# A change to a kernel

A Trainium2 kernel in Tile. Each change is traced through the code before it is run; then its result is given, and at the end why.

## The inputs

From the reference program:

~~~python
D_MODEL = 1024
BATCH = 1
SEQ = 256
DEPTH = 2
HEAD_DIM = 64
N_HEADS = D_MODEL // HEAD_DIM
N_KV_HEADS = 4
GROUP = N_HEADS // N_KV_HEADS
ROPE_THETA = 10000.0
RMS_EPS = 1e-6
NEG_INF = -1e30
POS_INF = 1e30
IDX_HEADS = 8
IDX_DIM = HEAD_DIM
DSA_TOPK = 256
DSA_Q_BLOCK = 128
CMP_LEN = 32
CMP_STRIDE = 16
CMP_HIDDEN = 256
SLC_LEN = 64
SLC_TOPN = 16
WINDOW = 512
NSA_Q_BLOCK = 64
N_NSA_BRANCH = 3
D_FF = 256 * ((8 * D_MODEL // 3 + 255) // 256)
N_EXPERTS = 8
TOP_K_EXPERTS = 2
D_FF_EXPERT = 7 * D_MODEL // 2
N_A_LAYERS = max(1, DEPTH // 2)
N_B_LAYERS = DEPTH - N_A_LAYERS
N_DENSE_LAYERS = (DEPTH + 1) // 2
N_MOE_LAYERS = DEPTH // 2
A_WIDTHS = (N_HEADS * HEAD_DIM, N_KV_HEADS * HEAD_DIM, N_KV_HEADS * HEAD_DIM, IDX_HEADS * IDX_DIM, IDX_DIM, IDX_HEADS)
A_IN = sum(A_WIDTHS)
B_IN = N_HEADS * HEAD_DIM + N_NSA_BRANCH * N_HEADS
KV_WIDTH = 2 * N_NSA_BRANCH * N_KV_HEADS * HEAD_DIM
kernel_name = 'yoco_dsa_nsa_adaln_moe_trunk'
F32 = jnp.float32
~~~

The reference program's inputs, by name, type and shape:

~~~text
x: float32 [1, 256, 1024]
c: float32 [1, 1024]
positions: int32 [1, 256]
attn_gain: float32 [2, 1024]
ffn_gain: float32 [2, 1024]
w_ada: float32 [2, 1024, 6144]
b_ada: float32 [2, 6144]
a_w_in: float32 [1, 1024, 2120]
a_w_out: float32 [1, 1024, 1024]
b_w_q: float32 [1, 1024, 1072]
b_w_out: float32 [1, 1024, 1024]
kv_gain: float32 [1024]
w_kv_ada: float32 [1024, 2048]
b_kv_ada: float32 [2048]
w_kv: float32 [1024, 1536]
cmp_pe_k: float32 [32, 64]
cmp_w1_k: float32 [2048, 256]
cmp_w2_k: float32 [256, 64]
cmp_pe_v: float32 [32, 64]
cmp_w1_v: float32 [2048, 256]
cmp_w2_v: float32 [256, 64]
ffn_w_gate: float32 [1, 1024, 2816]
ffn_w_up: float32 [1, 1024, 2816]
ffn_w_down: float32 [1, 2816, 1024]
moe_w_router: float32 [1, 1024, 8]
moe_w_gate: float32 [1, 8, 1024, 3584]
moe_w_up: float32 [1, 8, 1024, 3584]
moe_w_down: float32 [1, 8, 3584, 1024]
final_gain: float32 [1024]
~~~

## The kernel

This version passes the check below. Parts that the changes do not touch are left out, as marked.

~~~python
from contextlib import ExitStack
import numpy as np
import concourse.bass as bass
import concourse.tile as tile
from concourse import mybir
from concourse.masks import make_identity
from concourse._compat import with_exitstack
F32 = mybir.dt.float32
F32R = mybir.dt.float32r
BF16 = mybir.dt.bfloat16
I32 = mybir.dt.int32
U32 = mybir.dt.uint32
AF = mybir.ActivationFunctionType
ALU = mybir.AluOpType
AX = mybir.AxisListType
PSUM = bass.MemoryType.PSUM
D = 1024
SEQ = 256
NT = 2
NH = 16
NKV = 4
GRP = 4
HD = 64
IDXH = 8
TOPK = 64
NCMP = 15
DFF = 2816
NE = 8
DFFE = 3584
EPS = 1e-6
NEG = -1e30
SENT = -3e38
INV_FREQ = np.array([
# ... lines 34 to 39 left out
def trunk(ctx: ExitStack, tc: tile.TileContext, I, out, dbg=None):
    nc = tc.nc
    V, S, G, T = nc.vector, nc.scalar, nc.gpsimd, nc.tensor
    dbg = dbg or {}
    def dump(name, ap):
        if name in dbg:
            nc.sync.dma_start(dbg[name], ap)
    const = ctx.enter_context(tc.tile_pool(name="const", bufs=1))
    small = ctx.enter_context(tc.tile_pool(name="small", bufs=3))
    psum = ctx.enter_context(tc.tile_pool(name="ps", bufs=1, space=PSUM))
    hlp = ctx.enter_context(tc.tile_pool(name="hl", bufs=4))
    rawp = ctx.enter_context(tc.tile_pool(name="raw", bufs=8))
    xrp = ctx.enter_context(tc.tile_pool(name="xr", bufs=1))
    phA = ctx.enter_context(ExitStack())
    vec = phA.enter_context(tc.tile_pool(name="vec", bufs=1))
    up = phA.enter_context(tc.tile_pool(name="up", bufs=1))
    stAda = ExitStack()
    adap = stAda.enter_context(tc.tile_pool(name="ada", bufs=1))
    once, ring = [], [lambda: rawp.tile([128, 2048], F32, name="raw")]
    def raw_tile():
        if once:
            return once.pop(0)()
        ring.append(ring.pop(0))
        return ring[-1]()
    def ps_mm():
        return psum.tile([128, 512], F32, name="mm", bufs=4)
    def ps_tp():
        return psum.tile([128, 512], F32, name="tp", bufs=2)
    def ps_y():
        return psum.tile([128, 512], F32, name="y", bufs=2)
    ccol = const.tile([128, 8], F32, name="ccol")
    nc.sync.dma_start(ccol, I["c"].rearrange("o (p j) -> (o p) j", j=8))
    cact = const.tile([128, 8], F32, name="cact")
    S.activation(cact, ccol, AF.Silu)
    identF = const.tile([128, 128], F32, name="identF")
    make_identity(nc, identF)
    identB = const.tile([128, 128], BF16, name="identB")
    make_identity(nc, identB)
    onesF = const.tile([128, 128], F32, name="onesF")
    G.memset(onesF, 1.0)
    cz = const.tile([128, 8, 32], F32, name="cz")
    G.memset(cz, 0.0)
    V.tensor_copy(cz[:, :, 0], cact)
    halves = const.tile([128, 2], F32, name="halves")
# ... lines 84 to 86 left out
    h = const.tile([128, NT, D], F32, name="h")
    x_src = I["x"].rearrange("o (t p) d -> p (o t) d", p=128)
    vrow = adap.tile([40, 128], F32, name="vrow")
# ... lines 90 to 92 left out
    brow = adap.tile([112, 128], F32, name="brow")
    nc.scalar.dma_start(brow[0:96], I["b_ada"].rearrange("l (k p) -> (l k) p", p=128))
    nc.scalar.dma_start(brow[96:112], I["b_kv_ada"].rearrange("(k p) -> k p", p=128))
    prow = const.tile([2, 128], I32, name="prow")
    nc.scalar.dma_start(prow, I["positions"].rearrange("o (t p) -> (o t) p", p=128))
    invb = const.tile([128, 32], F32, name="invb")
    inv = I["inv_freq"]
    nc.scalar.dma_start(invb, bass.AP(tensor=inv.tensor, offset=inv.offset, ap=[[0, 128], [1, 32]]))
    cb = const.tile([128, 256], F32, name="cb")
# ... lines 102 to 104 left out
    cbB = const.tile([128, 256], BF16, name="cbB")
    V.tensor_copy(cbB, cb)
    tp = ps_tp()
    T.transpose(tp[:, 0:40], vrow, identF[:40, :40])
    gcol = const.tile([128, 40], F32, name="gcol")
    V.tensor_copy(gcol, tp[:, 0:40])
    tp = ps_tp()
    T.transpose(tp[:, 0:112], brow, identF[:112, :112])
    bcol = const.tile([128, 112], F32, name="bcol")
    V.tensor_copy(bcol, tp[:, 0:112])
    act, wait = [cact], []
    def zero_of(dep):
        zero = small.tile([128, 1], F32, name="hold", bufs=6)
        V.tensor_scalar(zero.bitcast(I32), dep.bitcast(I32), 0, None, op0=ALU.bitwise_and)
        return zero
    def hold(*zeros):
        wait.extend(zeros)
    def hold_ada(dep):
        act[0] = small.tile([128, 8], F32, name="act", bufs=2)
        V.tensor_scalar(act[0], cact, zero_of(dep), None, op0=ALU.add)
    def ada(pool, w, col):
        acc = pool.tile([128, 1024], F32, name="acc", bufs=2)
# ... lines 127 to 137 left out
    def cols(acc, n):
        p = ps_tp()
        for k in range(n // 128):
            T.matmul(p[:, k:k + 1], acc[:, k * 128:(k + 1) * 128], onesF[:, 0:1], start=True, stop=True)
        return p[:, 0:n // 128]
    def as_shift(dst, p, b0):
        V.tensor_tensor(dst, p, b0, op=ALU.add)
    def as_scale(dst, p, b0, g):
        V.scalar_tensor_tensor(dst, p, 1.0, b0, op0=ALU.add, op1=ALU.add)
        V.tensor_tensor(dst, dst, g, op=ALU.mult)
    def to_cols(dst, b0, gain=None):
        def end(acc):
            p = cols(acc, 1024)
            if gain is None:
                as_shift(dst, p, bcol[:, b0:b0 + 8])
            else:
                as_scale(dst, p, bcol[:, b0:b0 + 8], gcol[:, gain:gain + 8])
        return end
    def bias_rows(name, l, col, pool):
        dst = pool.tile([128, D], F32, name=name)
        b = I["b_ada"]
        nc.sync.dma_start(dst, bass.AP(tensor=b.tensor, offset=b.offset + l * 6 * D + col, ap=[[0, 128], [1, D]]))
        return dst
    def to_rows(dst):
        def end(acc):
            for n in range(2):
                c = slice(n * 512, (n + 1) * 512)
                p = ps_tp()
                T.matmul(p, onesF, acc[:, c], start=True, stop=True)
                V.tensor_tensor(dst[:, c], dst[:, c], p, op=ALU.add)
        return end
    ada_jobs = []
    def ada_job(pool, w, col, end):
        def steps():
            for acc in ada(pool, w, col):
                yield
            end(acc)
        ada_jobs.append(steps())
    def fill(n=1):
        while n > 0 and ada_jobs:
            try:
                next(ada_jobs[0])
                n -= 1
            except StopIteration:
                ada_jobs.pop(0)
    def ada_row(pool, w, col, end, bufs):
        wv = w.rearrange("(p j) n -> p j n", j=8)
        for n in range(2):
# ... lines 186 to 193 left out
            row = pool.tile([128, 512], F32, name="srow", bufs=bufs)
            S.copy(row, p)
            end(row, n)
    def row_to_cols(dst, b0, gain=None):
        def end(row, n):
            ns = slice(n * 4, n * 4 + 4)
            b = bcol[:, b0 + n * 4:b0 + n * 4 + 4]
            p = cols(row, 512)
            if gain is None:
                as_shift(dst[:, ns], p, b)
            else:
                as_scale(dst[:, ns], p, b, gcol[:, gain + n * 4:gain + n * 4 + 4])
        return end
    def row_to_rows(dst):
        def end(row, n):
            p = ps_tp()
            T.matmul(p, onesF, row, start=True, stop=True)
            c = slice(n * 512, (n + 1) * 512)
            V.tensor_tensor(dst[:, c], dst[:, c], p, op=ALU.add)
        return end
    def ada_pe(pool, w, col, end, bufs=2):
        ada_jobs.append(ada_row(pool, w, col, end, bufs))
    def drain(left=0):
        while len(ada_jobs) > left:
            fill()
    def column(name):
        return const.tile([128, 8], F32, name=name)
    stats = []
    def new_stats(after=None):
        zero = small.tile([128, 1], F32, name="zero", bufs=2)
        if after is None:
            G.memset(zero, 0.0)
        else:
            V.tensor_scalar(zero.bitcast(I32), after.bitcast(I32), 0, None, op0=ALU.bitwise_and)
        S.activation(zero, zero, AF.Sqrt)
        stats.append((small.tile([128, NT, 2], F32, name="ss", bufs=2), zero))
    def stat(t, n):
        ss, zero = stats[-1]
        junk = small.tile([128, 512], BF16, name="junk", bufs=1)
        S.activation(junk, h[:, t, n * 512:(n + 1) * 512], AF.Square, bias=zero, accum_out=ss[:, t, n:n + 1])
    def rstd(t, rs):
        ss = stats[-1][0]
        V.tensor_tensor(rs, ss[:, t, 0:1], ss[:, t, 1:2], op=ALU.add)
        V.tensor_scalar(rs, rs, 1.0 / D, EPS, op0=ALU.mult, op1=ALU.add)
        S.activation(rs, rs, AF.Sqrt)
        V.reciprocal(rs, rs)
    def rms(n=0, jobs=False):
        xr = xrp.tile([128, 2048], F32, name="xr").rearrange("p (t d) -> p t d", t=NT)
        res = []
        for t in range(NT):
            rs = small.tile([128, 1], F32, name="rs", bufs=4)
# ... lines 245 to 251 left out
        return res
    def split(hi, lo, src, zero=None, zhi=None):
        if zhi is None:
            S.copy(hi, src)
        else:
            S.activation(hi, src, AF.Identity, bias=zhi)
        if zero is None:
            V.tensor_tensor(lo, src, hi.bitcast(F32), op=ALU.subtract)
        else:
            V.scalar_tensor_tensor(lo, src, zero, hi.bitcast(F32), op0=ALU.add, op1=ALU.subtract)
    def new_u():
        return up.tile([128, 8, SEQ], F32R, name="uh"), up.tile([128, 8, SEQ], F32R, name="ul")
    def mod_T(xn, Ac, Bc, u=None, kks=range(4)):
        uh, ul = u or new_u()
        for kk in kks:
# ... lines 267 to 271 left out
            for i in range(2):
                k = kk * 2 + i
                pk = p[:, i * 256:(i + 1) * 256]
                u = small.tile([128, SEQ], F32, name="u", bufs=2)
# ... lines 276 to 279 left out
    def stream(src, K, n, fills=0):
        sv = src.rearrange("(k p) n -> p k n", p=128)
        step = min(K, 4 if 256 < n < 512 else 2048 // n)
        for k in range(0, K, step):
            kn = min(step, K - k)
            rv = raw_tile()[:, 0:kn * n].rearrange("p (k n) -> p k n", k=kn)
            nc.sync.dma_start(rv, sv[:, k:k + kn])
            fill(fills)
            yield k, kn, rv
    HLW = 1024
    def split_parts(rv, kk, n):
        step = max(1, HLW // n)
        for k in range(0, kk, step):
            kn = min(step, kk - k)
            wh = hlp.tile([128, HLW], F32R, name="wh")
            wl = hlp.tile([128, HLW], F32R, name="wl")
            whv = wh[:, 0:kn * n].rearrange("p (k n) -> p k n", k=kn)
            wlv = wl[:, 0:kn * n].rearrange("p (k n) -> p k n", k=kn)
            split(whv, wlv, rv[:, k:k + kn], *(wait.pop(0) if wait else ()))
            for i in range(kn):
                yield k + i, whv[:, i], wlv[:, i]
    def parts(src, K, n, fills=0):
        for k0, kk, rv in stream(src, K, n, fills):
            for k, wh, wl in split_parts(rv, kk, n):
                yield k0 + k, wh, wl
    def mm3(dst, xh, xl, wh, wl, start, stop):
        T.matmul(dst, xh, wh, start=start, stop=False)
        T.matmul(dst, xl, wh, start=False, stop=False)
        T.matmul(dst, xh, wl, start=False, stop=stop)
    def proj(uh, ul, src, n, K=8, fills=0, tail=0):
        pt = [ps_mm() for _ in range(NT)]
        held = []
        for k, wh, wl in parts(src, K, n, fills):
            held.append((k, wh, wl))
            if k < K - tail or k == K - 1:
                for t in range(NT):
                    s = slice(t * 128, (t + 1) * 128)
                    for k_, wh_, wl_ in held:
                        mm3(pt[t][:, 0:n], uh[:, k_, s], ul[:, k_, s], wh_, wl_, k_ == 0, k_ == K - 1)
                held = []
        return pt
    def rope(ps, t, nh, dst, pool, dup=False, w=512):
        x = ps.rearrange("p (n d) -> p n d", d=HD)
        t1 = pool.tile([128, w], F32, name="t1", bufs=2)[:, 0:nh * HD].rearrange("p (n d) -> p n d", d=HD)
        t2 = pool.tile([128, w], F32, name="t2", bufs=1)[:, 0:nh * HD].rearrange("p (n d) -> p n d", d=HD)
# ... lines 325 to 338 left out
    def transposes(srcs):
        p = ps_tp()
        for i, s in enumerate(srcs):
            T.transpose(p[:, i * 128:(i + 1) * 128], s, identF)
        return p
    def residual(pt_of, gate, t, n):
        c = slice(n * 512, (n + 1) * 512)
        V.tensor_tensor(pt_of, pt_of, gate[:, c], op=ALU.mult)
        V.tensor_tensor(h[:, t, c], h[:, t, c], pt_of, op=ALU.add)
        stat(t, n)
    prowf = const.tile([2, 128], F32, name="prowf")
    V.tensor_copy(prowf, prow)
    tp = ps_tp()
    T.transpose(tp[:, 0:2], prowf, identF[:2, :2])
    pos = const.tile([128, 2], F32, name="pos")
    V.tensor_copy(pos, tp[:, 0:2])
    CC = const.tile([128, NT, HD], F32, name="CC")
    SS = const.tile([128, NT, HD], F32, name="SS")
    MAGIC = 12582912.0
# ... lines 358 to 361 left out
    PI = 3.14159250259399
    ang = const.tile([128, NT, 32], F32, name="ang")
    red = const.tile([128, NT, 32], F32, name="red")
# ... lines 365 to 367 left out
    V.tensor_scalar(red, red, MAGIC, None, op0=ALU.add)
    V.tensor_scalar(red, red, MAGIC, None, op0=ALU.subtract)
# ... lines 370 to 383 left out
    IDXC = ((1536, 320), (1856, 264))
# ... lines 385 to 387 left out
    for q in range(2):
# ... lines 389 to 407 left out
        srow = adap.tile([128, 512], F32, name="srow", bufs=2)
# ... lines 409 to 416 left out
        for (c0, n), pt in zip(IDXC, pts):
# ... lines 418 to 426 left out
    ap_ = stA.enter_context(tc.tile_pool(name="attA", bufs=1))
    iqT = ap_.tile([128, 4, SEQ], F32, name="iqT")
    ikT = ap_.tile([128, SEQ], F32, name="ikT")
    qT = ap_.tile([128, 8, SEQ], F32, name="qT")
    vA = ap_.tile([128, NT, 256], F32, name="vA")
    iw = ap_.tile([128, NT, IDXH], F32, name="iw")
    xi = [ap_.tile([128, 584], F32, name="xi", bufs=4) for t in range(NT)]
# ... lines 434 to 436 left out
    for t in range(NT):
        s = slice(t * 128, (t + 1) * 128)
        riq = ap_.tile([128, 512], F32, name="rq", bufs=3)
        rik = ap_.tile([128, 128], F32, name="rik", bufs=2)
# ... lines 441 to 446 left out
    kT = ap_.tile([128, NKV, SEQ], F32, name="iqT")
    kv = proj(uh, ul, w_in[:, 1024:1536], 512)
    scs = []
    for t in range(NT):
        nk = (t + 1) * 128
        sc = ap_.tile([128, SEQ], F32, name="sc", bufs=2)[:, 0:nk]
        for iq in range(2):
# ... lines 454 to 459 left out
            for i in range(2):
                rl = ap_.tile([128, 2, SEQ], F32, name="pe", bufs=2)
# ... lines 462 to 468 left out
    for t in range(NT):
        rk = ap_.tile([128, 512], F32, name="rq", bufs=3)
# ... lines 471 to 474 left out
    selB = [ap_.tile([128, (t + 1) * 128], BF16, name=f"selB{t}") for t in range(NT)]
    for n in range(2):
        pt = proj(uh, ul, w_in[:, n * 512:(n + 1) * 512], 512)
        sc = scs[n]
        m8 = ap_.tile([128, 8], F32, name="m8", bufs=2)
# ... lines 480 to 484 left out
        for t in range(NT):
            rq = ap_.tile([128, 512], F32, name="rq", bufs=3)
# ... lines 487 to 490 left out
    def new_o(pool):
        return pool.tile([128, 8, SEQ], F32R, name="uh"), pool.tile([128, 8, SEQ], F32R, name="ul")
# ... lines 493 to 499 left out
    for t in range(NT):
        nk = (t + 1) * 128
        ts = slice(t * 128, (t + 1) * 128)
        for gg in range(2):
            po = ps_y()
            for g in (gg * 2, gg * 2 + 1):
# ... lines 506 to 514 left out
                for i in range(2):
                    mx = small.tile([128, 2], F32, name="mx")
                    V.tensor_reduce(mx, pp[i], axis=AX.X, op=ALU.max, negate=True)
                    pe = ap_.tile([128, 2, SEQ], F32, name="pe", bufs=2)
                    sm = small.tile([128, 2], F32, name="sm")
                    for j in range(2):
                        S.activation(pe[:, j, 0:nk], pp[i][:, j], AF.Exp, bias=mx[:, j:j + 1], accum_out=sm[:, j:j + 1])
                    rs = small.tile([128, 2], F32, name="rs2")
# ... lines 523 to 526 left out
                    pT.append(ap_.tile([128, 584], F32, name="xi", bufs=4))
# ... lines 528 to 547 left out
    def gated(pool, pg, pu, n, sgb=2):
        sg = pool.tile([128, 512], F32, name="sg", bufs=sgb)
        S.activation(sg[:, 0:n], pg[:, 0:n], AF.Silu)
        V.tensor_tensor(sg[:, 0:n], sg[:, 0:n], pu[:, 0:n], op=ALU.mult)
        return sg
    def hidden_T(th, tl, sg, n):
        p = transposes([sg[:, i * 128:(i + 1) * 128] for i in range(n // 128)])
        pv = p[:, 0:n].rearrange("p (i t) -> p i t", t=128)
        kb = n // 128
        S.copy(th[:, 0:kb], pv)
        V.tensor_tensor(tl[:, 0:kb], pv, th[:, 0:kb].bitcast(F32), op=ALU.subtract)
        return th, tl
    stF = ExitStack()
    fp = stF.enter_context(tc.tile_pool(name="ffn", bufs=1))
    main = ring[0]
    once[:] = [main] * 6 + [lambda n=n: fp.tile([128, 2048], F32, name=n) for n in ("ff", "ht0", "ht1")]
    ring[:] = [main] * 8 + [lambda: fp.tile([128, 2048], F32, name="fraw")]
# ... lines 565 to 572 left out
    def ffn_T(block):
        v = fp.tile([128, 2048], F32, name=f"ht{block[0] // 512 % 2}").bitcast(F32R).rearrange(
            "p (t u k c) -> p t u k c", t=NT, u=2, k=4)
        return [hidden_T(v[:, t, 0], v[:, t, 1], block[2][t], block[1]) for t in range(NT)]
    def ffn_down(blocks, ht, last=False):
        c0 = blocks[0][0]
# ... lines 579 to 583 left out
        if not ff:
            ff.append(fp.tile([128, 2048], F32, name="ff").rearrange("p (t d) -> p t d", t=NT))
        for nn in range(2):
# ... lines 587 to 606 left out
    pend, ht = [], []
    for c0, n in chunks:
# ... lines 609 to 625 left out
    bp = stB.enter_context(tc.tile_pool(name="attB", bufs=1))
    stC = ExitStack()
    cmp_ = stC.enter_context(tc.tile_pool(name="cmpB", bufs=1))
    xn = rms(4)
    kh, kl = mod_T(xn, Akv, Bkv)
    wr = const.tile([128, 8, NE], F32, name="wr")
    nc.sync.dma_start(wr, I["moe_w_router"][0].rearrange("(k p) e -> p k e", p=128))
    wrs = const.tile([128, 8, NE], F32, name="wrs")
# ... lines 634 to 637 left out
    wrb = const.tile([128, NE], F32, name="wrb")
# ... lines 639 to 643 left out
    kT = bp.tile([128, NKV, 2, SEQ], F32, name="kT")
    vB = bp.tile([128, NT, 2, 256], F32, name="vB")
    qT = bp.tile([128, 8, SEQ], F32, name="qT")
    w_kv = I["w_kv"]
    peT = {}
    for sfx in "kv":
        perow = cmp_.tile([16, 128], F32, name="perow", bufs=1)
# ... lines 651 to 653 left out
        peT[sfx] = cmp_.tile([128, 16], F32, name="peT", bufs=2)
        V.tensor_copy(peT[sfx], p[:, 0:16])
    w2k = cmp_.tile([128, 2, 2, HD], F32, name="w2k")
    w2v = cmp_.tile([128, 2, HD], F32, name="w2v")
# ... lines 658 to 660 left out
    KT2 = [cmp_.tile([128, NKV, SEQ], F32, name=f"KT2{i}") for i in range(2)]
    pt = proj(kh, kl, w_kv[:, 0:512], 512, fills=1)
    for t in range(NT):
        rk = bp.tile([128, 512], F32, name="rq", bufs=2)
        rope(pt[t][:, 0:256], t, 4, rk, bp, dup=True)
        rv = bp.tile([128, 512], F32, name="rq", bufs=2)
# ... lines 667 to 676 left out
    for br in range(2):
        pt = proj(kh, kl, w_kv[:, (br + 1) * 512:(br + 2) * 512], 512, fills=1)
        for t in range(NT):
            rk = bp.tile([128, 512], F32, name="rq", bufs=2)
# ... lines 681 to 685 left out
    for kt, sfx in zip(KT2, "kv"):
        X = cmp_.tile([128, 16, NKV, NCMP], F32, name="X", bufs=2)
# ... lines 688 to 696 left out
        j0, jn, _ = pieces[0]
# ... lines 698 to 701 left out
    hr = cmp_.tile([128, 256], F32, name="hr", bufs=1)
# ... lines 703 to 707 left out
    for i, hr in enumerate(hid):
# ... lines 709 to 712 left out
        hd = cmp_.tile([128, 2, NKV, 32], F32, name="hid", bufs=2)
# ... lines 714 to 721 left out
    kcT = bp.tile([128, NKV, NCMP], F32, name="kcT")
    V.tensor_copy(kcT, p[:, 0:128].rearrange("p (g n) -> p g n", g=4)[:, :, 0:15])
    dump("kcT", kcT)
    VCP = bp.tile([128, NKV, 2, 128], F32, name="VCP")
    G.memset(VCP, 0.0)
    p = ps_tp()
    for g in range(NKV):
        for cbk in range(2):
            hv = cmp_.tile([128, 4, 32], F32, name="hv", bufs=2)
# ... lines 731 to 734 left out
        rows = slice(hi * 32, hi * 32 + 32)
# ... lines 736 to 739 left out
    cp = stB.enter_context(tc.tile_pool(name="cp", bufs=1))
    w_q = I["b_w_q"][0]
    sg = bp.tile([128, NT, NH, 3], F32, name="sgate")
    cbias = cp.tile([128, NT, NCMP], F32, name="cbias")
    valid = cp.tile([128, NT], F32, name="valid")
# ... lines 745 to 751 left out
    pcT = cp.tile([128, NKV, SEQ], F32, name="pcT")
    def compressed(gg, t, ps):
# ... lines 754 to 761 left out
        s = cp.tile([128, 2, 4, NCMP], F32, name="scmp", bufs=1)
# ... lines 763 to 765 left out
        mx = small.tile([128, 8], F32, name="mx16", bufs=2)
        V.tensor_reduce(mx, sv, axis=AX.X, op=ALU.max)
        V.tensor_tensor(sv, sv, mx[:, :, None].to_broadcast([128, 8, NCMP]), op=ALU.subtract)
        S.activation(sv, sv, AF.Exp)
        sm = small.tile([128, 8], F32, name="sm16", bufs=2)
        V.tensor_reduce(sm, sv, axis=AX.X, op=ALU.add)
        rs = small.tile([128, 8], F32, name="rs16", bufs=2)
# ... lines 773 to 776 left out
        pc = cp.tile([128, 8, 32], F32, name="pc", bufs=1)
# ... lines 778 to 783 left out
    for c0, n, nh in ((768, 304, 4), (0, 512, 8), (512, 256, 4)):
        pt = proj(uh, ul, w_q[:, c0:c0 + n], n, fills=1)
        for t in range(NT):
            if n == 304:
                gx = small.tile([128, 48], F32, name="gx")
# ... lines 789 to 791 left out
            rq = bp.tile([128, 512], F32, name="rq", bufs=2)
# ... lines 793 to 803 left out
    for gg in range(2):
        for t in range(NT):
# ... lines 806 to 810 left out
            for g in (gg * 2, gg * 2 + 1):
                next(cnext, None)
                pT = [cp.tile([128, 4, 2, 128], F32, name="pT", bufs=4) for _ in range(2)]
                for j in range(2):
# ... lines 815 to 822 left out
                    for i in range(2):
                        hd = pr * 2 + i
                        mx = small.tile([128, 2], F32, name="mx")
                        V.tensor_reduce(mx, pp[i], axis=AX.X, op=ALU.max, negate=True)
                        pe = bp.tile([128, 512], F32, name=("rq", "t1")[i], bufs=2).rearrange("p (b k) -> p b k", b=2)
                        sm = small.tile([128, 2], F32, name="sm")
                        for b in range(2):
                            S.activation(pe[:, b, 0:nk], pp[i][:, b], AF.Exp, bias=mx[:, b:b + 1], accum_out=sm[:, b:b + 1])
                        rs = small.tile([128, 2], F32, name="rs2")
# ... lines 832 to 852 left out
    raw2 = ctx.enter_context(tc.tile_pool(name="raw2", bufs=2, side="right"))
    mq = ctx.enter_context(tc.tile_pool(name="moeq", bufs=1, side="right"))
    latep = ctx.enter_context(tc.tile_pool(name="late", bufs=1, side="right"))
    st3 = ExitStack()
    raw3 = st3.enter_context(tc.tile_pool(name="raw3", bufs=1, side="right"))
    stP = ExitStack()
    pre = stP.enter_context(tc.tile_pool(name="pre", bufs=1, side="right"))
    xh = mq.tile([128, NT, D], F32R, name="xh")
    xl = mq.tile([128, NT, D], F32R, name="xl")
    io = mq.tile([128, 256], F32, name="iota")
    G.iota(io, pattern=[[1, 256]], base=1, channel_multiplier=0, allow_small_or_imprecise_dtypes=True)
    tri = pre.tile([128, 128], F32, name="tri")
    G.memset(tri, 1.0)
    G.affine_select(tri, tri, pattern=[[1, 128]], compare_op=ALU.is_ge, fill=0.0, base=0, channel_multiplier=-1)
    hT = pre.tile([128, 8, SEQ], F32, name="hT")
    rs = mq.tile([128, NT], F32, name="rsr")
    sel = mq.tile([128, NT, NE], F32, name="sel")
    gate = mq.tile([128, NT, NE], F32, name="egate")
    rk = mq.tile([128, NT, NE], F32, name="rk")
    lgp = [ps_y() for _ in range(NT)]
    pick2 = []
    def router(n):
        for t in range(NT):
            for k in range(n * 4, n * 4 + 4):
                T.matmul(lgp[t][:, 0:NE], hT[:, k, t * 128:(t + 1) * 128], wr[:, k], start=(k == 0), stop=(k == 7))
    def turned(t, n):
        ts = slice(t * 128, (t + 1) * 128)
        p = transposes([h[:, t, (n * 4 + i) * 128:(n * 4 + i + 1) * 128] for i in range(4)])
        (V.tensor_copy if t else S.copy)(hT[:, n * 4:n * 4 + 4, ts], p.rearrange("p (i q) -> p i q", i=4))
    def choose(t):
        lg = mq.tile([128, NE], F32, name="lg", bufs=2)
# ... lines 884 to 886 left out
        m8 = small.tile([128, 8], F32, name="m8")
        V.max(m8, lg)
        ix = small.tile([128, 8], U32, name="ix")
        V.max_index(ix, m8, lg)
        ixf = small.tile([128, 2], F32, name="ixf")
        V.tensor_scalar(ixf, ix[:, 0:2], 1.0, None, op0=ALU.add)
        m0 = small.tile([128, NE], F32, name="m0")
        m1_ = small.tile([128, NE], F32, name="m1")
# ... lines 895 to 913 left out
    first = zero_of(rs[:, 1:2])
    for t in range(NT):
        choose(t)
    def low():
        for t in range(NT):
            r = rs[:, t:t + 1]
            if t == 1:
                r = mq.tile([128, 1], F32, name="rs2")
                V.tensor_scalar(r, rs[:, t:t + 1], zero_of(rk[:, 1, 0:1]), None, op0=ALU.add)
            V.scalar_tensor_tensor(xl[:, t], h[:, t], r, xh[:, t].bitcast(F32), op0=ALU.mult, op1=ALU.subtract)
        hold((first, None), *[(zero_of(xl[:, 1, 0:1]), first)] * 3)
# ... lines 925 to 927 left out
    mp = ctx.enter_context(tc.tile_pool(name="moe", bufs=1))
    main, wide = ring[0], lambda: raw2.tile([128, 2048], F32, name="raw")
    once[:] = [main] * 2 + [lambda: raw3.tile([128, 2048], F32, name="raw")] + [main] * 6 + [wide] * 2 \
        + [lambda: xrp.tile([128, 2048], F32, name="xr"), lambda: latep.tile([128, 2048], F32, name="late")]
    ring[:] = [main] * 8 + [wide] * 2
    def gates(dep):
        zero = zero_of(dep)
        for t, (m8, m0, m1_) in enumerate(pick2):
            w = small.tile([128, 4], F32, name="w4")
            V.scalar_tensor_tensor(w[:, 0:1], m8[:, 1:2], zero, m8[:, 0:1], op0=ALU.add, op1=ALU.subtract)
            S.activation(w[:, 1:2], w[:, 0:1], AF.Exp)
            V.tensor_scalar(w[:, 0:1], w[:, 1:2], 1.0, None, op0=ALU.add)
            V.reciprocal(w[:, 2:3], w[:, 0:1])
            V.tensor_tensor(w[:, 3:4], w[:, 1:2], w[:, 2:3], op=ALU.mult)
            V.tensor_scalar(m0, m0, w[:, 2:3], None, op0=ALU.mult)
            V.scalar_tensor_tensor(gate[:, t], m1_, w[:, 3:4], m0, op0=ALU.mult, op1=ALU.add)
    SLOTS = [128] * 4 + [64] * 4
    ORDER = [0, 4, 1, 5, 2, 6, 3, 7]
    rkS = mq.tile([128, NT, NE], F32, name="rkS")
    gateS = mq.tile([128, NT, NE], F32, name="gateS")
    place, over = {0: 0}, []
    def rank():
        p = ps_tp()
        for t in range(NT):
            T.matmul(p[:, 0:NE], onesF, sel[:, t], start=(t == 0), stop=(t == 1))
        cnt = mp.tile([128, NE], F32, name="cnt", bufs=1)
        V.tensor_copy(cnt, p[:, 0:NE])
        key = mp.tile([128, NE], F32, name="key", bufs=1)
        V.scalar_tensor_tensor(key, cnt, 8.0, io[:, 0:NE], op0=ALU.mult, op1=ALU.subtract)
        V.tensor_scalar(key[:, 0:1], key[:, 0:1], 1e5, None, op0=ALU.add)
        k8 = mp.tile([128, 8], F32, name="k8", bufs=1)
        V.max(k8, key)
        ix = mq.tile([128, 8], U32, name="place")
        V.max_index(ix, k8, key)
        ixf = mp.tile([128, NE], F32, name="ixp", bufs=1)
        V.tensor_scalar(ixf, ix, 1.0, None, op0=ALU.add)
        one = mp.tile([128, NE, NE], F32, name="one", bufs=1)
        V.tensor_tensor(one, io[:, None, 0:NE].to_broadcast([128, NE, NE]),
                        ixf[:, :, None].to_broadcast([128, NE, NE]), op=ALU.is_equal)
        cS = mp.tile([128, NE], F32, name="cS", bufs=1)
        for dst, src in ((cS, cnt), *[(d[:, t], x[:, t]) for d, x in ((rkS, rk), (gateS, gate)) for t in range(NT)]):
            w = mp.tile([128, NE, NE], F32, name="byplace", bufs=1)
            V.tensor_tensor(w, one, src[:, None, :].to_broadcast([128, NE, NE]), op=ALU.mult)
            V.tensor_reduce(dst, w, axis=AX.X, op=ALU.add)
        mx = mp.tile([128, 2], F32, name="cmax", bufs=1)
        V.tensor_reduce(mx, cS.rearrange("p (u r) -> p u r", u=2), axis=AX.X, op=ALU.max)
        V.tensor_scalar(mx[:, 1:2], mx[:, 1:2], 64.0, mx[:, 0:1], op0=ALU.add, op1=ALU.max)
        cint = mq.tile([128, 1], I32, name="cint")
        V.tensor_copy(cint, mx[:, 1:2])
        over.append(cint)
        return ix.bitcast(I32)
    def count():
        return nc.values_load(over[0][0:1, 0:1], min_val=0, max_val=512,
                              skip_runtime_bounds_check_because="counts of 256 tokens")
    def expert_of(r, ix):
        if r not in place:
            place[r] = nc.values_load(ix[0:1, r:r + 1], engines=(mybir.EngineType.SP,), min_val=0, max_val=NE - 1,
                                      skip_runtime_bounds_check_because="an index among 8")
    def weights(w, r):
        e = place[r]
        if isinstance(e, int):
            return I[w][0, e]
        return I[w][0][bass.ds(e, 1)].rearrange("o k n -> (o k) n")
    def heavy_inputs():
        e = mp.tile([128, 2048], F32, name="e")
        return [e[:, j * 1024:(j + 1) * 1024].bitcast(F32R).rearrange("p (k c) -> p k c", k=8) for j in range(2)]
    light_room, turn_of = [], [0, 0]
    def light_part(i):
        if not light_room:
            light_room.append(xrp.tile([128, 2048], F32, name="xr"))
            gfx = light_part(2)
            V.tensor_copy(gfx[0:64], gf1[0:64, 0:512])
            V.tensor_copy(gfx[64:128], gf1[64:128, 512:1024])
        return light_room[0][:, i * 512:(i + 1) * 512]
    def light_inputs():
        turn_of[0] += 1
        return light_part(turn_of[0] % 2).rearrange("p (k c) -> p k c", k=8)
    CHS = [(0, 2048), (2048, 1536)]
    hid_pool, late = [], []
    def pick(heavy, light, ranks, bases, got):
        P = mp.tile([128, NT, 256], F32R, name="P", bufs=2)
        for t in range(NT):
            if heavy is not None:
                b = bases[heavy]
                V.tensor_scalar(P[:, t, 0:128], io[:, b:b + 128], ranks[:, t, heavy:heavy + 1], None, op0=ALU.is_equal)
            if light is not None:
                b = bases[light]
                V.tensor_scalar(P[:, t, 128:256].rearrange("p (u c) -> p u c", u=2),
                                io[:, None, b:b + 64].to_broadcast([128, 2, 64]), ranks[:, t, light:light + 1], None,
                                op0=ALU.is_equal)
        if heavy is not None:
            eh, el = heavy_inputs()
            got[heavy] = P[:, :, 0:128], (eh, el)
        if light is not None:
            ex = light_inputs()
            got[light] = P[:, :, 128:256], ex
        a, z = 0 if heavy is not None else 128, 128 if light is None else 192
        for kk in range(4):
            yield
            p = ps_tp()
            for i in range(2):
                k = kk * 2 + i
                n = 0
                for xx in (xh, xl):
                    for t in range(NT):
                        T.matmul(p[:, i * 256 + a:i * 256 + z], xx[:, t, k * 128:(k + 1) * 128], P[:, t, a:z],
                                 start=(n == 0), stop=(n == 3))
                        n += 1
            for i in range(2):
                k = kk * 2 + i
                c, b = Af1[:, k:k + 1], Bf1[:, k:k + 1]
                if heavy is not None:
                    u = small.tile([128, SEQ], F32, name="u", bufs=2)[:, 0:128]
                    pk = p[:, i * 256:i * 256 + 128]
                    if i == 0:
                        S.activation(u, pk, AF.Identity, bias=b, scale=c)
                    else:
                        V.tensor_scalar(u, pk, c, b, op0=ALU.mult, op1=ALU.add)
                    split(eh[:, k], el[:, k], u)
                if light is not None:
                    V.tensor_scalar(ex[:, k], p[:, i * 256 + 128:i * 256 + 192], c, b, op0=ALU.mult, op1=ALU.add)
    def chunks_up(r, w, c0, n, got, box, between):
        heavy, hf = SLOTS[r] == 128, n // 2
        for k in range(8):
            raw = []
            def load(k=k, raw=raw):
                raw.append(raw_tile()[:, 0:n])
                nc.sync.dma_start(raw[0], weights(w, r)[:, c0:c0 + n].rearrange("(k p) n -> p k n", p=128)[:, k])
                if k == 0:
                    box[:] = []
            def prepare(c, load=load, raw=raw):
                if c == 0:
                    load()
                if heavy:
                    cn = min(HLW, n - c)
                    wh = hlp.tile([128, HLW], F32R, name="wh")[:, 0:cn]
                    wl = hlp.tile([128, HLW], F32R, name="wl")[:, 0:cn]
                    split(wh, wl, raw[0][:, c:c + cn], *(wait.pop(0) if wait else ()))
                    return wh, wl
                return raw[0]
            def use(c, w_, k=k):
                x = got[r][1]
                if not box:
                    box.extend(ps_mm() for _ in range(n // 512 if heavy else 2))
                if heavy:
                    for q in range(0, min(HLW, n - c), 512):
                        cs = slice(q, q + 512)
                        mm3(box[(c + q) // 512], x[0][:, k], x[1][:, k], w_[0][:, cs], w_[1][:, cs], k == 0, k == 7)
                else:
                    for q in range(0, hf, 512):
                        qn = min(512, hf - q)
                        for i in range(2):
                            T.matmul(box[q // 512][64 * i:64 * i + 64, 0:qn], x[:, k],
                                     w_[:, i * hf + q:i * hf + q + qn], start=(k == 0), stop=(k == 7))
                if c + HLW >= (n if heavy else 0) and k % 2 and between:
                    between.pop(0)()
            for c in range(0, n if heavy else 1, HLW):
                yield (lambda c=c, prepare=prepare: prepare(c)), (lambda w_, c=c, use=use: use(c, w_))
    AHEAD = 2
    def run(work):
        work, queue, ready = iter(work), [], 0
        while True:
            while ready <= AHEAD:
                item = next(work, None)
                if item is None:
                    break
                prepare, use = item
                queue.append((use, prepare and prepare(), prepare is not None))
                ready += prepare is not None
            if not queue:
                return
            use, w_, counted = queue.pop(0)
            use(w_ if counted else [x for _, x, _ in queue if isinstance(x, tuple)])
            ready -= counted
    def slots(r, P):
        turn_of[1] = (turn_of[1] + 1) % 4
        o = 1024 + 256 * turn_of[1]
        PT = late_room()[:, o:o + 256].bitcast(F32R).rearrange("p (t q) -> p t q", t=NT)
        p = ps_tp()
        for t in range(NT):
            T.transpose(p[:, t * 128:(t + 1) * 128], P[:, t].bitcast(F32), identF)
        S.copy(PT, p[:, 0:256].rearrange("p (t q) -> p t q", t=NT))
        p = ps_tp()
        for t in range(NT):
            T.matmul(p[:, 0:1], P[:, t].bitcast(F32), gateS[:, t, r:r + 1], start=(t == 0), stop=(t == 1))
        gs = small.tile([128, 1], F32, name="gs", bufs=4)
        V.tensor_copy(gs, p[:, 0:1])
        return PT, gs
    def late_room():
        if not late:
            late.append(latep.tile([128, 2048], F32, name="late"))
        return late[0]
    def turns(r, n, sg, ht):
        heavy, NB = SLOTS[r] == 128, n // 256
        nb = 2 * NB if heavy else NB
        if heavy:
            ht.extend(hid_pool[0].tile([128, 16, 128], F32R, name=x) for x in ("th", "tl"))
        else:
            ht.append(hid_pool[0].tile([128, 16, 128], F32, name="lh", tag="th"))
        v = sg[:, 0:nb * 128].rearrange("s (i p j) -> s i j p", j=NB, p=128)
        def step(b0):
            bn = min(4, nb - b0)
            p = transposes([v[:, b // NB, b % NB] for b in range(b0, b0 + bn)])
            pv = p[:, 0:bn * 128].rearrange("p (i t) -> p i t", t=128)
            bs = slice(b0, b0 + bn)
            S.copy(ht[0][:, bs], pv)
            if heavy:
                V.tensor_tensor(ht[1][:, bs], pv, ht[0][:, bs].bitcast(F32), op=ALU.subtract)
        return [lambda b0=b0: step(b0) for b0 in range(0, nb, 4)]
    def chunks_down(r, c0, n, i, ht, py):
        NB, heavy = n // 256, SLOTS[r] == 128
        for j0 in range(0, NB, 2):
            raw = []
            def prepare(j, j0=j0, raw=raw):
                if j == 0:
                    src = weights("moe_w_down", r)[c0 + i * n // 2:c0 + (i + 1) * n // 2]
                    raw.append(raw_tile().rearrange("p (j n) -> p j n", j=2))
                    nc.sync.dma_start(raw[0], src.rearrange("(p j) n -> p j n", j=NB)[:, j0:j0 + 2])
                if not heavy:
                    return raw[0]
                wh = hlp.tile([128, HLW], F32R, name="wh")
                wl = hlp.tile([128, HLW], F32R, name="wl")
                split(wh, wl, raw[0][:, j], *(wait.pop(0) if wait else ()))
                return wh, wl
            def use(j, w_, j0=j0):
                tt = ht[r, c0, n]
                if c0 + i + j0 + j == 0:
                    py[r] = [ps_y() for _ in range(SLOTS[r] // 64)]
                for jj in (j,) if heavy else (0, 1):
                    b = j0 + jj
                    a, z = c0 + i + b == 0, c0 + n == DFFE and i == 1 and b == NB - 1
                    for nn in range(2):
                        cs = slice(nn * 512, (nn + 1) * 512)
                        if heavy:
                            mm3(py[r][nn], tt[0][:, i * NB + b], tt[1][:, i * NB + b], w_[0][:, cs], w_[1][:, cs], a, z)
                        else:
                            T.matmul(py[r][0][64 * nn:64 * nn + 64], tt[0][:, b, 64 * i:64 * i + 64], w_[:, jj, cs],
                                     start=a, stop=z)
            for j in range(2 if heavy else 1):
                yield (lambda j=j, prepare=prepare: prepare(j)), (lambda w_, j=j, use=use: use(j, w_))
    def back(r, py, PT, gs, last):
        light = SLOTS[r] == 64
        for nn in range(2):
            c = slice(nn * 512, (nn + 1) * 512)
            rows = slice(64 * nn, 64 * nn + 64) if light else slice(0, 128)
            if not (light and nn):
                yh, yl = (late_room()[:, i * 512:(i + 1) * 512].bitcast(F32R) for i in range(2))
                V.scalar_tensor_tensor(py[nn], py[nn], gs, light_part(2) if light else gf1[:, c], op0=ALU.mult, op1=ALU.mult)
                split(yh, yl, py[nn])
            yield
            for t in range(NT):
                p = ps_tp()
                T.matmul(p, PT[rows, t], yh[rows], start=True, stop=False)
                T.matmul(p, PT[rows, t], yl[rows], start=False, stop=True)
                V.tensor_tensor(h[:, t, c], h[:, t, c], p, op=ALU.add)
                if last:
                    stat(t, nn)
    def experts(bases, first):
        got, at, py, ht = {}, {}, {}, {}
        steps = pick(0, None, rk if first else rkS, bases, got)
        next(steps)
        if first:
            low()
        for _ in steps:
            pass
        if first:
            gates(got[0][1][1][:, 7, 0:1])
            ix = rank()
        between, deferred, nxt, sgs = [], [], [iter(())], {}
        def added(r):
            last = r == ORDER[-1]
            steps = back(r, py[r], *at[r], last)
            if last:
                for _ in steps:
                    pass
                return
            next(steps)
            (deferred if SLOTS[r] == 64 else between).extend([lambda: next(steps), lambda: next(steps, None)])
        def begin(at_, r):
            if at_ == 0:
                nxt[0] = pick(None, ORDER[1], rkS, bases, got)
            elif at_ % 2 and at_ + 1 < NE:
                nxt[0] = pick(ORDER[at_ + 1], ORDER[at_ + 2], rkS, bases, got)
            if SLOTS[r] == 64:
                between.extend(deferred)
                deferred.clear()
        def zero_after(split_, i):
            return zero_of(split_[1][i][:, 0:1].bitcast(F32)) if len(split_) > 1 else None
        def gated_of(key, box, split_):
            r, c0, n = key
            zero = zero_after(split_, 0)
            if not hid_pool:
                st3.close()
                hid_pool.append(ctx.enter_context(tc.tile_pool(name="hid", bufs=1, side="right")))
            sg = sgs[key] = hid_pool[0].tile([128, 2048], F32, name="sg")
# ... lines 1223 to 1229 left out
        def hidden_of(key, at_, box, split_):
            r, c0, n = key
            zero = zero_after(split_, 1)
            sg, hf = sgs[key], n if SLOTS[r] == 128 else n // 2
            for q, p in zip(range(0, hf, 512), box):
                qn = min(512, hf - q)
# ... lines 1236 to 1240 left out
            while between:
                between.pop(0)()
            for _ in range(2 if c0 else 3):
                next(nxt[0], None)
            if c0 == 0:
                at[r] = slots(r, got[r][0])
                if first:
                    for q in ORDER[at_ + 1:at_ + 2]:
                        expert_of(q, ix)
        def turn(key):
            ht[key] = []
            between[0:0] = turns(key[0], key[2], sgs[key], ht[key])
        def plan():
            prev = None
            def half(i):
                if prev is not None:
                    r, c0, n = prev
                    yield from chunks_down(r, c0, n, i, ht, py)
                    if i and c0 + n == DFFE:
                        yield None, lambda _, r=r: added(r)
            for at_, r in enumerate(ORDER):
                yield None, lambda _, at_=at_, r=r: begin(at_, r)
                for c0, n in CHS:
                    key, box = (r, c0, n), []
                    yield from chunks_up(r, "moe_w_gate", c0, n, got, box, between)
                    yield None, lambda z, key=key, box=box: gated_of(key, box, z)
                    yield from half(0)
                    box = []
                    yield from chunks_up(r, "moe_w_up", c0, n, got, box, between)
                    yield None, lambda z, key=key, at_=at_, box=box: hidden_of(key, at_, box, z)
                    yield from half(1)
                    prev = key
                    yield None, lambda _, key=key: turn(key)
            def end():
                new_stats(sgs[prev][:, 0:1])
                while between:
                    between.pop(0)()
            yield None, lambda _: end()
            for i in range(2):
                yield from half(i)
        run(plan())
    experts([0] * NE, True)
    most = count()
    rs = small.tile([128, NT], F32, name="rsf", bufs=1)
    for t in range(NT):
        rstd(t, rs[:, t:t + 1])
# ... lines 1287 to 1290 left out
    with tc.If(most > 128):
        experts(SLOTS, False)
        for t in range(NT):
            rstd(t, rs[:, t:t + 1])
    dump("h3", h)
    o_dst = out.rearrange("o (t p) d -> p (o t) d", p=128)
    for n in range(2):
        c = slice(n * 512, (n + 1) * 512)
        for t in range(NT):
            V.scalar_tensor_tensor(h[:, t, c], h[:, t, c], rs[:, t:t + 1], fgb[:, c], op0=ALU.mult, op1=ALU.mult)
            nc.sync.dma_start(o_dst[:, t, c], h[:, t, c])
_INS = ['x', 'c', 'positions', 'attn_gain', 'ffn_gain', 'w_ada', 'b_ada', 'a_w_in', 'a_w_out', 'b_w_q', 'b_w_out',
        'kv_gain', 'w_kv_ada', 'b_kv_ada', 'w_kv', 'cmp_pe_k', 'cmp_w1_k', 'cmp_w2_k', 'cmp_pe_v', 'cmp_w1_v',
        'cmp_w2_v', 'ffn_w_gate', 'ffn_w_up', 'ffn_w_down', 'moe_w_router', 'moe_w_gate', 'moe_w_up', 'moe_w_down',
        'final_gain']
def kernel(**inputs):
    import concourse.bacc as bacc
    from concourse.bass_utils import run_bass_kernel_spmd
    nc = bacc.Bacc("TRN2", target_bir_lowering=False, num_devices=1)
    arrays, aps = {}, {}
    for name in _INS + ["inv_freq"]:
        a = INV_FREQ if name == "inv_freq" else np.ascontiguousarray(inputs[name])
        arrays["in_" + name] = a
        aps[name] = nc.dram_tensor("in_" + name, a.shape, mybir.dt.from_np(a.dtype), kind="ExternalInput").ap()
    out = nc.dram_tensor("out_0", (1, SEQ, D), F32, kind="ExternalOutput").ap()
# ... lines 1316 to 1320 left out
~~~

## The check

Each version is built for the chip and then run in the instruction-level simulator with its race detector on. The run must end, and the outputs must be finite and agree with the reference within bounds. A version can fail by a data race, a semaphore race, a deadlock, NaN or inf, wrong values, a read of memory that it has not written, or a refusal by the build. The simulator fills memory that was never written with NaN and refuses most reads of bytes that still belong to an earlier tile. Tile gives a tile its slot at its first write; tiles of one tag take their slots in the order in which the code first writes them, while other ready work may be reordered; a deadlock over slots is found when the kernel is built.

## Change 1, to the kernel above

~~~diff
--- before.py
+++ after.py
@@ -1099,9 +1099,9 @@
             use, w_, counted = queue.pop(0)
             use(w_ if counted else [x for _, x, _ in queue if isinstance(x, tuple)])
             ready -= counted
-    def slots(r, P):
-        turn_of[1] = (turn_of[1] + 1) % 4
-        o = 1024 + 256 * turn_of[1]
+    def slots(r, P, last):
+        turn_of[1] = (turn_of[1] + 1) % 3
+        o = 1024 + 256 * (3 if last else turn_of[1])
         PT = late_room()[:, o:o + 256].bitcast(F32R).rearrange("p (t q) -> p t q", t=NT)
         p = ps_tp()
         for t in range(NT):
@@ -1110,7 +1110,7 @@
         p = ps_tp()
         for t in range(NT):
             T.matmul(p[:, 0:1], P[:, t].bitcast(F32), gateS[:, t, r:r + 1], start=(t == 0), stop=(t == 1))
-        gs = small.tile([128, 1], F32, name="gs", bufs=4)
+        gs = small.tile([128, 1], F32, name="gl" if last else "gs", bufs=1 if last else 4)
         V.tensor_copy(gs, p[:, 0:1])
         return PT, gs
     def late_room():
@@ -1134,7 +1134,7 @@
             if heavy:
                 V.tensor_tensor(ht[1][:, bs], pv, ht[0][:, bs].bitcast(F32), op=ALU.subtract)
         return [lambda b0=b0: step(b0) for b0 in range(0, nb, 4)]
-    def chunks_down(r, c0, n, i, ht, py):
+    def chunks_down(r, c0, n, i, ht, py, first):
         NB, heavy = n // 256, SLOTS[r] == 128
         for j0 in range(0, NB, 2):
             raw = []
@@ -1152,7 +1152,7 @@
             def use(j, w_, j0=j0):
                 tt = ht[r, c0, n]
                 if c0 + i + j0 + j == 0:
-                    py[r] = [ps_y() for _ in range(SLOTS[r] // 64)]
+                    py[r] = [ps_tp()] if first and r == ORDER[-1] else [ps_y() for _ in range(SLOTS[r] // 64)]
                 for jj in (j,) if heavy else (0, 1):
                     b = j0 + jj
                     a, z = c0 + i + b == 0, c0 + n == DFFE and i == 1 and b == NB - 1
@@ -1165,7 +1165,7 @@
                                      start=a, stop=z)
             for j in range(2 if heavy else 1):
                 yield (lambda j=j, prepare=prepare: prepare(j)), (lambda w_, j=j, use=use: use(j, w_))
-    def back(r, py, PT, gs, last):
+    def back(r, py, PT, gs):
         light = SLOTS[r] == 64
         for nn in range(2):
             c = slice(nn * 512, (nn + 1) * 512)
@@ -1180,8 +1180,6 @@
                 T.matmul(p, PT[rows, t], yh[rows], start=True, stop=False)
                 T.matmul(p, PT[rows, t], yl[rows], start=False, stop=True)
                 V.tensor_tensor(h[:, t, c], h[:, t, c], p, op=ALU.add)
-                if last:
-                    stat(t, nn)
     def experts(bases, first):
         got, at, py, ht = {}, {}, {}, {}
         steps = pick(0, None, rk if first else rkS, bases, got)
@@ -1195,9 +1193,10 @@
             ix = rank()
         between, deferred, nxt, sgs = [], [], [iter(())], {}
         def added(r):
-            last = r == ORDER[-1]
-            steps = back(r, py[r], *at[r], last)
-            if last:
+            if first and r == ORDER[-1]:
+                return
+            steps = back(r, py[r], *at[r])
+            if r == ORDER[-1]:
                 for _ in steps:
                     pass
                 return
@@ -1243,10 +1242,12 @@
             for _ in range(2 if c0 else 3):
                 next(nxt[0], None)
             if c0 == 0:
-                at[r] = slots(r, got[r][0])
+                at[r] = slots(r, got[r][0], first and r == ORDER[-1])
                 if first:
                     for q in ORDER[at_ + 1:at_ + 2]:
                         expert_of(q, ix)
+                    if at_ == 1:
+                        most.append(count())
         def turn(key):
             ht[key] = []
             between[0:0] = turns(key[0], key[2], sgs[key], ht[key])
@@ -1255,7 +1256,7 @@
             def half(i):
                 if prev is not None:
                     r, c0, n = prev
-                    yield from chunks_down(r, c0, n, i, ht, py)
+                    yield from chunks_down(r, c0, n, i, ht, py, first)
                     if i and c0 + n == DFFE:
                         yield None, lambda _, r=r: added(r)
             for at_, r in enumerate(ORDER):
@@ -1272,31 +1273,48 @@
                     prev = key
                     yield None, lambda _, key=key: turn(key)
             def end():
-                new_stats(sgs[prev][:, 0:1])
+                if first:
+                    new_stats(sgs[prev][:, 0:1])
                 while between:
                     between.pop(0)()
             yield None, lambda _: end()
-            for i in range(2):
-                yield from half(i)
+            yield from half(0)
+            if first:
+                rest.extend((use, prepare()) for prepare, use in half(1) if prepare)
+            else:
+                yield from half(1)
+        rest = []
         run(plan())
-    experts([0] * NE, True)
-    most = count()
+        r = ORDER[-1]
+        return rest, py.get(r), at[r]
+    most = []
+    rest, py, (PT, gs) = experts([0] * NE, True)
     rs = small.tile([128, NT], F32, name="rsf", bufs=1)
-    for t in range(NT):
-        rstd(t, rs[:, t:t + 1])
     fgb = wide()[:, 0:1024]
     ring[:] = [main]
     fg = I["final_gain"]
     nc.sync.dma_start(fgb, bass.AP(tensor=fg.tensor, offset=fg.offset, ap=[[0, 128], [1, D]]))
-    with tc.If(most > 128):
+    with tc.If(most[0] > 128):
         experts(SLOTS, False)
-        for t in range(NT):
-            rstd(t, rs[:, t:t + 1])
+    for use, w_ in rest:
+        use(w_)
+    yh, yl = (late_room()[:, i * 512:(i + 1) * 512].bitcast(F32R) for i in range(2))
+    V.scalar_tensor_tensor(py[0], py[0], gs, light_part(2), op0=ALU.mult, op1=ALU.mult)
+    split(yh, yl, py[0])
+    o_dst = out.rearrange("o (t p) d -> p (o t) d", p=128)
+    for t in range(NT):
+        for nn in range(2):
+            c, rows = slice(nn * 512, (nn + 1) * 512), slice(64 * nn, 64 * nn + 64)
+            p = ps_mm()
+            T.matmul(p, PT[rows, t], yh[rows], start=True, stop=False)
+            T.matmul(p, PT[rows, t], yl[rows], start=False, stop=True)
+            V.tensor_tensor(h[:, t, c], h[:, t, c], p, op=ALU.add)
+            stat(t, nn)
     dump("h3", h)
-    o_dst = out.rearrange("o (t p) d -> p (o t) d", p=128)
-    for n in range(2):
-        c = slice(n * 512, (n + 1) * 512)
-        for t in range(NT):
+    for t in range(NT):
+        rstd(t, rs[:, t:t + 1])
+        for nn in range(2):
+            c = slice(nn * 512, (nn + 1) * 512)
             V.scalar_tensor_tensor(h[:, t, c], h[:, t, c], rs[:, t:t + 1], fgb[:, c], op0=ALU.mult, op1=ALU.mult)
             nc.sync.dma_start(o_dst[:, t, c], h[:, t, c])
 _INS = ['x', 'c', 'positions', 'attn_gain', 'ffn_gain', 'w_ada', 'b_ada', 'a_w_in', 'a_w_out', 'b_w_q', 'b_w_out',
~~~

### Trace

1. Hunks in order.
- `slots`: the PT turn goes mod 4 to mod 3, and the last expert of the first pass gets columns 1792:2048 of `late`. The gate scalar gets tag `gl`, one buffer.
- `chunks_down`: `py[7]` of the first pass comes from tag `tp` instead of `y`.
- `back`: `stat` is removed.
- `added`: returns at once for expert 7 of the first pass.
- `hidden_of`: `count()` moves to `at_ == 1`.
- `plan`: `new_stats` only in the first pass; half 1 of the last block is prepared into `rest` and not used there.
- Tail: `rest` is used after the `If`, then the return matmuls on `ps_mm`, `stat`, `rstd` and the stores.

2. PT turns. Expert at position a writes PT in `hidden_of` at `c0 == 0`. A heavy expert is returned during a+1. A light one is deferred, moved into `between` by `begin` at a+2, and flushed before `slots` of a+2. So at most positions a+1 and a+2 are live plus one finishing, and three turns are enough. Turns 0..2 cover 1024:1792; the last covers 1792:2048 with no overlap. Within the second pass `last` is False, so 1792:2048 is not rewritten. This closes on `o = 1024 + 256 * (3 if last else turn_of[1])`.

3. `gs` for expert 7. Does the second pass recycle it? It allocates tag `gs`, while the held one is `gl`, made once. No conflict.

4. `py[7]` in `tp`, two slots. The first write is at c0=0, i=0, j0=0, while block (7, 2048, 1536) is under way. It holds one bank through the `If`. Other users of `tp` are `pick`, `slots`, `transposes` and `back`; each evacuates its tile before the next is needed, e.g. `V.tensor_copy(gs, p[:, 0:1])`. One slot suffices for those. In the second pass heavy experts take both `y` banks, which are free. Expert 7 writes partitions 0:64 and 64:128, different quadrants, so each `start` clears only its own quadrants. Clean.

5. Raw tiles held in `rest`. Per expert: 32 from up/gate (8 k × 2 matrices × 2 blocks), plus 8 + 6 from down, 46 in all. Eight experts give 368. `once` has 2+1+6+2+1+1 = 13. The last three have indices 365..367, ring positions 352..354, mod 10 = 2, 3, 4: all `main`. The wide positions 348 and 349 are indices 361 and 362, whose uses are before the `If`. So `fgb = wide()` finds a slot. Inside the `If`, `ring[:] = [main]` with eight buffers, three held, leaves five; `AHEAD = 2` needs no more than about four. Closes.

6. Generator mechanics. `rest.extend((use, prepare()) for prepare, use in half(1) if prepare)` runs when `run` pulls past half 0, with `prev = (7, 2048, 1536)`. Expert 7 is light, NB=6, j0 = 0, 2, 4, so three items whose `prepare` only loads. The trailing `None` item is dropped, so `added(7)` is not called. `rest` is bound before `run(plan())`. Both calls return `at[7]`. Python is sound.

7. What do the held uses read besides raw? `use` has `tt = ht[r, c0, n]`, then `tt[0][:, b, 64 * i:64 * i + 64]` as the stationary operand. For r=7 that tile comes from `turns`: `hid_pool[0].tile([128, 16, 128], F32, name="lh", tag="th")`. The pool is `tc.tile_pool(name="hid", bufs=1, side="right")`, so tag `th` has one slot. It was written by the `turn` steps flushed in `end()`. Half 0 reads columns 0:64 before the `If`; half 1 reads columns 64:128 in `for use, w_ in rest`, after the `If`. The slot is therefore owned by this tile until three items' worth of matmuls after the `If` are done.

8. Does the `If` body need that slot? `experts(SLOTS, False)` starts with r=0, `SLOTS[0] == 128`, heavy. After the gate and up of (0, 0, 2048), `turn(key)` calls `turns`, and `ht.extend(hid_pool[0].tile([128, 16, 128], F32R, name=x) for x in ("th", "tl"))` allocates tag `th`. `hid_pool` is already filled, so it is the same pool with the same single slot. Its first write is `S.copy(ht[0][:, bs], pv)`, inside the `If`. It needs the release of the old `lh`, and the release depends on the PE reads that follow the `If`. The block is scheduled as a discrete unit, and nothing outside can be interleaved into it, so those reads come wholly before it or wholly after it. They come later in the code and accumulate into `py`.

9. Is there an escape? A runtime count of at most 128 would skip the body, but slot allocation happens at build whichever branch is taken. Separate copies of the hidden tile do not exist: the change gave own homes to PT, `gl`, `py` and raw, but none to `lh`. In the earlier code both halves of expert 7 were issued before the `If`, so this demand is new. With those reads left behind the block, the cycle stands.

10. Other held state. `light_part(2)` holds the gate columns; `light_inputs` only uses parts 0 and 1. `sg` of expert 7 is last read in `end()` and the turns, before the `If`. `e` is not read by `rest`. `yh` and `yl` are written after the `If`, before their readers.

11. Statistics and count. `new_stats` runs once; `stat` for t, nn in all four combinations writes all of `ss` before `rstd`. `over[0]` is filled by `rank()` before `at_ == 1`. `most[0]` exists. The tail adds act on `h` after the body's adds. No fault. `gated_of` and `hidden_of` are partly left out, but their printed allocations do not touch `th`.

12. Weighing. One fault is taken as certain: with those reads left behind the `If`, single-slot tag `th` is held across it by `lh` while the body must write new `th` tiles. It arises at scheduling, before any simulation. The forecast is a slot deadlock found by the build.

Verdict before the run: it deadlocks (chance of passing: 4 in 100).

### Result

The version deadlocked.

~~~text
DeadlockException: Deadlock detected!
Tile tp_11464 (needed by I-11459, BassTileConditionalBlock from kernel.py::1297) is waiting for a slot of tag 'tp' (without tag= or offset=, a tile's tag is its name) of pool 'ps' (bufs=2); only 1 of that tag's slots is held (by tp_11322), but this control-flow block can't start until as many are free as its body uses.
If the tiles on a line above must be live at the same time, raise bufs= for their tag or give some of them another tag.
  line 1334, in kernel: with tile.TileContext(nc) as tc:
~~~

## Trying a fix

The block at line 1297, the `If` body, needs two slots of `tp` (`bufs=2`), but `tp_11322` holds one. That is `py[7]`: `[ps_tp()] if first and r == ORDER[-1]` takes it, and after the `If` the held `use` calls write it and the tail's `V.scalar_tensor_tensor` and `split` read it. The body calls `ps_tp` throughout and starts as a unit, so it waits for a bank released only behind it. Step 4's one remaining slot was not enough. The change also keeps `lh` in one-slot `th`, and `raw` slots, for matmuls written after the `If`. All eight PSUM banks are allotted, so a repair has to empty `py[7]` before the `If` and resume in a fresh bank. Held weights fit the two `raw2` slots, the hidden slice `cz`, the partial sum the unused part 3 of `xr`.

~~~diff
--- before.py
+++ after.py
@@ -1153,8 +1153,9 @@
                 tt = ht[r, c0, n]
                 if c0 + i + j0 + j == 0:
-                    py[r] = [ps_tp()] if first and r == ORDER[-1] else [ps_y() for _ in range(SLOTS[r] // 64)]
+                    py[r] = [ps_y() for _ in range(SLOTS[r] // 64)]
                 for jj in (j,) if heavy else (0, 1):
                     b = j0 + jj
-                    a, z = c0 + i + b == 0, c0 + n == DFFE and i == 1 and b == NB - 1
+                    end = 1 if first and r == ORDER[-1] else NB - 1
+                    a, z = c0 + i + b == 0, c0 + n == DFFE and i == 1 and b == end
                     for nn in range(2):
                         cs = slice(nn * 512, (nn + 1) * 512)
@@ -1281,5 +1282,8 @@
             yield from half(0)
             if first:
-                rest.extend((use, prepare()) for prepare, use in half(1) if prepare)
+                down = [item for item in half(1) if item[0]]
+                yield down[0]
+                ring[:] = [wide]
+                rest.extend(prepare() for prepare, _ in down[1:])
             else:
                 yield from half(1)
@@ -1287,19 +1291,27 @@
         run(plan())
         r = ORDER[-1]
-        return rest, py.get(r), at[r]
+        if first:
+            V.tensor_copy(hs, ht[(r, *CHS[-1])][0][:, 2:6, 64:128])
+            V.tensor_copy(light_part(3), py[r][0])
+        return rest, at[r]
     most = []
-    rest, py, (PT, gs) = experts([0] * NE, True)
+    hs = cz.rearrange("p a b -> p (a b)").rearrange("p (b c) -> p b c", b=4)
+    rest, (PT, gs) = experts([0] * NE, True)
     rs = small.tile([128, NT], F32, name="rsf", bufs=1)
-    fgb = wide()[:, 0:1024]
     ring[:] = [main]
+    with tc.If(most[0] > 128):
+        experts(SLOTS, False)
+    fgb = main()[:, 0:1024]
     fg = I["final_gain"]
     nc.sync.dma_start(fgb, bass.AP(tensor=fg.tensor, offset=fg.offset, ap=[[0, 128], [1, D]]))
-    with tc.If(most[0] > 128):
-        experts(SLOTS, False)
-    for use, w_ in rest:
-        use(w_)
+    py = ps_mm()
+    for b in range(4):
+        for nn in range(2):
+            T.matmul(py[64 * nn:64 * nn + 64], hs[:, b], rest[b // 2][:, b % 2, nn * 512:(nn + 1) * 512],
+                     start=(b == 0), stop=(b == 3))
+    V.tensor_tensor(py, py, light_part(3), op=ALU.add)
     yh, yl = (late_room()[:, i * 512:(i + 1) * 512].bitcast(F32R) for i in range(2))
-    V.scalar_tensor_tensor(py[0], py[0], gs, light_part(2), op0=ALU.mult, op1=ALU.mult)
-    split(yh, yl, py[0])
+    V.scalar_tensor_tensor(py, py, gs, light_part(2), op0=ALU.mult, op1=ALU.mult)
+    split(yh, yl, py)
     o_dst = out.rearrange("o (t p) d -> p (o t) d", p=128)
     for t in range(NT):
~~~

No tile of `tp`, `y`, `th` or `rawp` now lives across the `If`. The first of three weight tiles is used before it; the other two wait in `raw2`, which the body does not touch, and `fgb` takes a main slot afterwards. Four hidden blocks of 64 columns fill the 256 of `cz` exactly. Remaining risks are a later use of `cz` in left-out lines, another held tag, or a space or register fault hidden behind this message. Chance of passing: 77 in 100.

The patched version passed the check.

The run confirms that no slot cycle is left; it was not run on a chip. The patch cures the fault for the check. It gives up part of the change, since one of expert 7's three last weight items is used before the `If`; it also loads `fgb` after the `If`, where the version before the change loaded it ahead. The moves of `lh` and the raw tiles were not tested alone, so their need is not proven. That `cz` is free by then was a guess at left-out lines; the passing run does not contradict it. Nothing printed shows whether the count in the check exceeded 128, so the run may not have entered the body. The words "has to" in the try are too strong: using all three items and running `back` for expert 7 before the `If`, as before the change, would also free the bank, at the price of the rest of the change.

## Why change 1 failed

The rule comes from the message: for a tag whose live tiles the body does not use, as here `tp`, a control-flow block starts only when as many slots are free as its body uses, not as many as it could manage with. A tile whose last reader has to follow work of the block, as `split(yh, yl, py[0])` does here because `back` in the body uses the same columns of `late`, cannot be released first, and neither side can move.

Before the change, `py[7]` came from `ps_y`, and `back` for the last expert ran inside `experts`, ahead of the `If`, so neither a `tp` nor a `y` tile was held across it.

On a chip. The build stops while the instructions are being ordered, so no program exists and nothing reaches a chip.

The trace in hindsight. The forecast of a slot deadlock was right, but the message names another tile: step 8 decided it on tag `th`, while the message names `tp`, which step 4 had cleared.

Step 4: "One slot suffices for those". By the message the block needs both, with one held.

Step 5: "leaves five; `AHEAD = 2` needs no more than about four". The block needs as many free as its body uses. With `ring[:] = [main]` that is likely all eight, against five free only as long as the matmuls that read the three held tiles are not ordered ahead of the block (not run).

Step 9: "own homes to PT, `gl`, `py` and raw". `py` shared `tp` with the body, and the held raw tiles shared `main`.

Step 12 calls the `th` fault certain. It is not: the reads of `lh` written after the `If` depend on nothing in the body, so they may be ordered ahead of the block, and the fault was not reported (not run alone). The patched version holds no slot of `th` or `main` for expert 7 across the `If`: it copies the hidden slice to `cz` before the `If` and keeps its two waiting weight tiles in `raw2`.

To carry over. When a tile that the body does not itself use is kept live across a control-flow block such as `tc.If`, compare for its tag the slots left free with the slots the body is counted as using, since the message shows that the block starts only when all of those are free. A body that could manage with fewer slots does not help.
